# Mixing phase of the hybrid stick-breaking and RWKV-7 block: trimming the first and last chunk's work, moving the zeroing of the second score buffer, and computing the first gate unit inside the mixing loop

A Trainium2 kernel in raw Bass, reviewed for correctness before it was run.

## The reference

~~~python
import jax, jax.numpy as jnp
from jax import lax
import numpy as np
D_MODEL = 1024
BATCH = 1
SEQ = 512
DEPTH = 1
N_META = 16
HEAD_DIM = 64
SB_HEADS = D_MODEL // (2 * HEAD_DIM)
RW_HEADS = D_MODEL // (2 * HEAD_DIM)
SB_WIDTH = SB_HEADS * HEAD_DIM
RW_WIDTH = RW_HEADS * HEAD_DIM
DECAY_LORA = 64
AAA_LORA = 64
GATE_LORA = 128
RW_SHIFT_WIDTH = 3 * RW_WIDTH + DECAY_LORA + AAA_LORA + GATE_LORA
P_IN = 3 * SB_WIDTH + RW_SHIFT_WIDTH + 2 * D_MODEL
D_FF = -(-8 * D_MODEL // (3 * 256)) * 256
Q_BLOCK = 128
RMS_EPS = 1e-6
GN_EPS = 64e-5
kernel_name = 'hybrid_stickbreak_rwkv7_block'
def rms_norm(x, g):
    xf = x.astype(jnp.float32)
    y = xf * lax.rsqrt(jnp.mean(xf * xf, axis=-1, keepdims=True) + RMS_EPS)
    return (y * g.astype(jnp.float32)).astype(x.dtype)
def token_shift(p, mu):
    prev = jnp.pad(p, ((0, 0), (1, 0), (0, 0)))[:, :-1]
    return p + mu * (prev - p)
def sb_block(q_blk, q_pos, k, v):
    T = k.shape[2]
    z = jnp.einsum('bhqd,bhsd->bhqs', q_blk, k).astype(jnp.float32) * (HEAD_DIM ** -0.5)
    visible = jnp.arange(T)[None, :] < q_pos[:, None]
    neg_log_1m_beta = jnp.where(visible, jax.nn.softplus(z), 0.0)
    between = lax.cumsum(neg_log_1m_beta, axis=3, reverse=True) - neg_log_1m_beta
    weights = jnp.where(visible, jnp.exp(jax.nn.log_sigmoid(z) - between), 0.0)
    return jnp.einsum('bhqs,bhsd->bhqd', weights.astype(v.dtype), v)
def stick_breaking_attention(q, k, v):
    B, T, _ = q.shape
    S = T - N_META
    nb = S // Q_BLOCK
    to_heads = lambda t: t.reshape(B, T, SB_HEADS, HEAD_DIM).transpose(0, 2, 1, 3)
    q, k, v = to_heads(q), to_heads(k), to_heads(v)
    lead = sb_block(q[:, :, :N_META], jnp.arange(N_META), k, v)
    qb = q[:, :, N_META:].reshape(B, SB_HEADS, nb, Q_BLOCK, HEAD_DIM).transpose(2, 0, 1, 3, 4)
    starts = N_META + Q_BLOCK * jnp.arange(nb)
    body = lambda args: sb_block(args[0], args[1] + jnp.arange(Q_BLOCK), k, v)
    out = lax.map(body, (qb, starts))
    out = out.transpose(1, 2, 0, 3, 4).reshape(B, SB_HEADS, S, HEAD_DIM)
    o = jnp.concatenate([lead, out], axis=2)
    return o.transpose(0, 2, 1, 3).reshape(B, T, SB_WIDTH)
def rwkv7_scan(r, decay, k, v, kk, a):
    B, T, H, N = r.shape
    def step(S, inp):
        r_t, w_t, k_t, v_t, kk_t, a_t = inp
        sa = jnp.einsum('bhvk,bhk->bhv', S, -kk_t)
        S = (S * w_t[:, :, None, :] + sa[..., None] * (kk_t * a_t)[:, :, None, :]
             + v_t[..., None] * k_t[:, :, None, :])
        y = jnp.einsum('bhvk,bhk->bhv', S, r_t)
        return S, y
    xs = tuple(jnp.moveaxis(t, 1, 0) for t in (r, decay, k, v, kk, a))
    S0 = jnp.zeros((B, H, N, N), jnp.float32)
    _, ys = lax.scan(step, S0, xs)
    return jnp.moveaxis(ys, 0, 1)
def rwkv7_time_mix(r, k, v, xw, xa, xg, decay_up, decay_base, aaa_up, aaa_base, gate_up,
                   k_k, k_a, r_k, ln_gain, ln_bias):
    B, T, _ = r.shape
    f32 = jnp.float32
    heads = lambda t: t.astype(f32).reshape(B, T, RW_HEADS, HEAD_DIM)
    w_log = -jax.nn.softplus(-(decay_base + jnp.tanh(xw) @ decay_up)) - 0.5
    decay = jnp.exp(-jnp.exp(w_log.astype(f32)))
    a = jax.nn.sigmoid(aaa_base + xa @ aaa_up)
    g = jax.nn.sigmoid(xg) @ gate_up
    kk = heads(k * k_k)
    kk = kk / jnp.maximum(jnp.sqrt(jnp.sum(kk * kk, axis=-1, keepdims=True)), 1e-12)
    k = k * (1.0 + (a - 1.0) * k_a)
    rh, kh, vh, ah = heads(r), heads(k), heads(v), heads(a)
    y = rwkv7_scan(rh, heads(decay), kh, vh, kk, ah)
    mu = jnp.mean(y, axis=-1, keepdims=True)
    var = jnp.mean(jnp.square(y - mu), axis=-1, keepdims=True)
    y = ((y - mu) * lax.rsqrt(var + GN_EPS)).reshape(B, T, RW_WIDTH)
    y = y * ln_gain.astype(f32) + ln_bias.astype(f32)
    bonus = jnp.sum(rh * kh * r_k.astype(f32), axis=-1, keepdims=True) * vh
    y = (y + bonus.reshape(B, T, RW_WIDTH)) * g.astype(f32)
    return y.astype(r.dtype)
def setup_inputs(seed: int = 0) -> dict:
    key = jax.random.key(seed)
    ks = jax.random.split(key, 26)
    nrm = lambda k, shape, s: jax.random.normal(k, shape, jnp.float32) * s
    L = DEPTH
    return {
        'x': nrm(ks[0], (BATCH, SEQ, D_MODEL), 1.0),
        'meta_tokens': nrm(ks[1], (N_META, D_MODEL), 1.0),
        'norm_mix_pre': 1.0 + nrm(ks[2], (L, D_MODEL), 0.05),
        'norm_mix_post': 1.0 + nrm(ks[3], (L, D_MODEL), 0.05),
        'w_in': nrm(ks[4], (L, D_MODEL, P_IN), D_MODEL ** -0.5),
        'rw_shift_mu': jax.random.uniform(ks[5], (L, RW_SHIFT_WIDTH), jnp.float32),
        'rw_decay_up': nrm(ks[6], (L, DECAY_LORA, RW_WIDTH), 0.5 * DECAY_LORA ** -0.5),
        'rw_decay_base': jax.random.uniform(ks[7], (L, RW_WIDTH), jnp.float32, -6.0, -1.0),
        'rw_aaa_up': nrm(ks[8], (L, AAA_LORA, RW_WIDTH), AAA_LORA ** -0.5),
        'rw_aaa_base': nrm(ks[9], (L, RW_WIDTH), 0.1),
        'rw_gate_up': nrm(ks[10], (L, GATE_LORA, RW_WIDTH), GATE_LORA ** -0.5),
        'rw_k_k': 0.85 + nrm(ks[11], (L, RW_WIDTH), 0.1),
        'rw_k_a': 1.0 + nrm(ks[12], (L, RW_WIDTH), 0.1),
        'rw_r_k': nrm(ks[13], (L, RW_HEADS, HEAD_DIM), 0.1),
        'rw_ln_gain': 1.0 + nrm(ks[14], (L, RW_WIDTH), 0.05),
        'rw_ln_bias': nrm(ks[15], (L, RW_WIDTH), 0.02),
        'w_branch_sb': nrm(ks[16], (L, SB_WIDTH, D_MODEL), SB_WIDTH ** -0.5),
        'w_branch_rw': nrm(ks[17], (L, RW_WIDTH, D_MODEL), RW_WIDTH ** -0.5),
        'w_out': nrm(ks[18], (L, D_MODEL, D_MODEL), D_MODEL ** -0.5),
        'norm_ffn_pre': 1.0 + nrm(ks[19], (L, D_MODEL), 0.05),
        'norm_ffn_post': 1.0 + nrm(ks[20], (L, D_MODEL), 0.05),
        'w_ffn_gate': nrm(ks[21], (L, D_MODEL, D_FF), D_MODEL ** -0.5),
        'w_ffn_up': nrm(ks[22], (L, D_MODEL, D_FF), D_MODEL ** -0.5),
        'w_ffn_down': nrm(ks[23], (L, D_FF, D_MODEL), D_FF ** -0.5),
    }
def reference(x, meta_tokens, norm_mix_pre, norm_mix_post, w_in, rw_shift_mu, rw_decay_up,
              rw_decay_base, rw_aaa_up, rw_aaa_base, rw_gate_up, rw_k_k, rw_k_a, rw_r_k,
              rw_ln_gain, rw_ln_bias, w_branch_sb, w_branch_rw, w_out, norm_ffn_pre,
              norm_ffn_post, w_ffn_gate, w_ffn_up, w_ffn_down):
    B = x.shape[0]
    meta = jnp.broadcast_to(meta_tokens[None].astype(x.dtype), (B, N_META, D_MODEL))
    h = jnp.concatenate([meta, x], axis=1)
    cut = [3 * SB_WIDTH, 3 * SB_WIDTH + RW_SHIFT_WIDTH, 3 * SB_WIDTH + RW_SHIFT_WIDTH + D_MODEL]
    rw_cut = [RW_WIDTH, 2 * RW_WIDTH, 3 * RW_WIDTH, 3 * RW_WIDTH + DECAY_LORA,
              3 * RW_WIDTH + DECAY_LORA + AAA_LORA]
    for l in range(DEPTH):
        u = rms_norm(h, norm_mix_pre[l]) @ w_in[l]
        u_sb, u_rw, gate_sb, gate_rw = jnp.split(u, cut, axis=-1)
        sq, sk, sv = jnp.split(u_sb, 3, axis=-1)
        o_sb = stick_breaking_attention(sq, sk, sv)
        u_rw = token_shift(u_rw, rw_shift_mu[l])
        rr, rk, rv, rxw, rxa, rxg = jnp.split(u_rw, rw_cut, axis=-1)
        o_rw = rwkv7_time_mix(rr, rk, rv, rxw, rxa, rxg, rw_decay_up[l], rw_decay_base[l],
                              rw_aaa_up[l], rw_aaa_base[l], rw_gate_up[l], rw_k_k[l], rw_k_a[l],
                              rw_r_k[l], rw_ln_gain[l], rw_ln_bias[l])
        merged = (jax.nn.sigmoid(gate_sb) * (o_sb @ w_branch_sb[l])
                  + jax.nn.sigmoid(gate_rw) * (o_rw @ w_branch_rw[l]))
        h = h + rms_norm(merged @ w_out[l], norm_mix_post[l])
        f = rms_norm(h, norm_ffn_pre[l])
        f = (jax.nn.silu(f @ w_ffn_gate[l]) * (f @ w_ffn_up[l])) @ w_ffn_down[l]
        h = h + rms_norm(f, norm_ffn_post[l])
    return h[:, N_META:]
_drawn_inputs = setup_inputs
def setup_inputs(seed=0):
    import zlib
    import numpy as np
    out = dict(_drawn_inputs(seed))
    spreads = {}
    factors = {'rw_decay_up': 5.002, 'rw_aaa_base': 2.815, 'rw_ln_bias': 5.548}
    for name, (base, spread) in spreads.items():
        noise = np.random.default_rng([zlib.crc32(name.encode()), seed]).standard_normal(out[name].shape)
        drawn = base * np.exp(spread * noise) if base else spread * noise
        out[name] = __import__('jax').numpy.asarray(drawn.astype(out[name].dtype))
    for name, factor in factors.items():
        out[name] = (out[name] * factor).astype(out[name].dtype)
    return out
~~~

## The kernel before

This version passed the check below.

Parts that the change does not touch are left out, as marked.

~~~python
from contextlib import ExitStack
import concourse.bass as bass
from concourse import mybir
F32 = mybir.dt.float32
F32R = mybir.dt.float32r
U8 = mybir.dt.uint8
ALU = mybir.AluOpType
ACT = mybir.ActivationFunctionType
P = 128
D = 1024
SEQ = 512
META = 16
T = META + SEQ
HALF = T // 2
KT = D // P
HD = 64
PAIRS = 4
C = 64
PAD = C - META
NC_ = 1 + SEQ // C
TP = NC_ * C
LEVELS = 6
DFF = 2816
FT = DFF // P
QB = SEQ // P
RMS_EPS = 1e-6
GN_EPS = 64e-5
DEC = 0.6065306597126334
BIG_Z = 40.0
N_ZERO = 9
HIDDEN = -1e30
SQ, SK, SV, RR, RK, RV, XWA, XG, GSB, GRW = 0, 4, 8, 12, 16, 20, 24, 25, 26, 34
V_MU, V_DB, V_AB, V_KK, V_KA, V_RK, V_LG, V_LB = 0, 14, 18, 22, 26, 30, 34, 38
NVEC = 42
K_ID, K_TRI, K_CTRI, K_BLK, K_BDS, K_LE, K_RST = 0, 128, 256, 384, 512, 640, 704
NK = K_RST + T
NB = LEVELS * P
RAW = 4
SPL = 2
BLOCKS = (4, 0, 1, 2, 3)
ORDER = [("xwa", XWA, 0), ("xg", XG, 0)]
# ... lines 42 to 44 left out
N_IN = len(ORDER)
AHEAD = 3
MERGE = []
# ... lines 48 to 52 left out
U_MIX = N_IN
U_OUT = U_MIX + 3 * KT
U_FFN = U_OUT + KT
U_DOWN = U_FFN + 2 * FT
N_UNITS = U_DOWN + FT
N_FFN_LOOP = 2 * FT // RAW
assert U_FFN % SPL == 0 and 2 * FT % RAW == 0 and RAW % SPL == 0
PREP_PE = ["decay", "aaa", "norm"]
PREP_ACT = ["sig", "ksq", "aaa", "inc", "inv", "exc", "rnorm"]
PREP_DVE = ["csum", "max", "recip", "kkn", "a", "bneg", "b", "k_a", "kmod", "rk"]
PREP_POOL = ["csum_x", "kk", "chunk", "r", "k"]
INV_ITEMS = {"B": ([], [], [], ["b0", "b1"]),
# ... lines 65 to 68 left out
SEQ_ITEMS = {"K": ([], [], [], ["k0", "k1", "a0", "a1", "kh", "bh"]),
# ... lines 70 to 74 left out
ATT_ITEMS = {**{f"Q{_j}": ([f"Q{_j}"], [f"z{_j}"], [], [f"m{_j}"] if _j < 4 else []) for _j in range(5)},
# ... lines 76 to 82 left out
ITEMS = {"inv": INV_ITEMS, "seq": SEQ_ITEMS, "att": ATT_ITEMS}
POST_PE = ["mean0", "mean1", "var0", "var1", "gate0", "gate1"]
POST_ACT = ["sq0", "sq1", "sqrt0", "sqrt1", "hi0", "hi1"]
POST_DVE = ["centre0", "centre1", "var0", "recip0", "var1", "recip1"] + \
           ["norm0", "gain0", "norm1", "gain1", "out0", "out1"]
POST_POOL = ["bonus0", "bonus1", "lo0", "lo1"]
OUT_ORDER = (3, 0, 1, 2)
DOWN_ORDER = (2, 3, 0, 1)
# ... lines 91 to 97 left out
TAIL_FFN = ["silu", "act", "hi", "lo"]
TAIL_2_ACT = tail_steps([["sq", "root"]])
TAIL_2 = tail_steps([["rec", "z", "res"]])
FFN_AT = len(TAIL_1)
LAST_AT = FFN_AT + FT * len(TAIL_FFN)
def after(steps, n, step):
    return n * len(steps) + steps.index(step) + 1
def mixing_order():
# ... lines 106 to 129 left out
        lots = [[("inv", c, inverse[r - half * c]) for c in range(e, NC_, 2) if 0 <= r - half * c < len(inverse)]
                for e in range(2)] + [seq]
        for i, lot in enumerate(lots):
            order += lot
            upto = (3 * r + i + 1) * len(att) // (3 * rounds)
            order += att[taken:upto]
            taken = upto
    return order
MIXING = mixing_order()
MIX_PE, MIX_ACT, MIX_DVE, MIX_POOL = (
    [(kind, n, step) for kind, n, item in MIXING for step in ITEMS[kind][item][e]] for e in range(4))
def upto(steps, kind, n, step):
    return steps.index((kind, n, step)) + 1
def build(nc, x, meta, w_in, w_sb, w_rw, w_out, w_g, w_u, w_d, decay_up, aaa_up, gate_up,
          vecs, g_mix_pre, g_mix_post, g_ffn_pre, g_ffn_post, kf, kb, out):
    with ExitStack() as ctx:
        def sem(name):
            return ctx.enter_context(nc.semaphore(name))
        base = (nc.sbuf_base + 31) // 32 * 32
        end = nc.sbuf_usable_end
# ... lines 150 to 236 left out
        NS = 1280 + SEQ
# ... lines 238 to 277 left out
        psum = ctx.enter_context(nc.psum_tensor("psum", [P, 8, 512], F32))
        def bank(b, n=512):
            return psum[:, b, 0:n]
        def both(b):
            return psum[:, b:b + 2, 0:HALF]
        def halves(ap):
            return ap.rearrange("p (a b) -> p a b", a=2)
        def quads(b, n):
            return psum[:, b, 0:PAIRS * n].rearrange("p (q n) -> p q n", q=PAIRS)
        ident_in = sem("ident_in")
# ... lines 288 to 307 left out
        in_out = sem("in_out")
        sh_diff = sem("shift_diff")
        shifted = sem("shifted")
        lora_act = sem("lora_act")
        v_tp = sem("v_tp")
        v_out = sem("v_out")
        prep_pe, prep_act, prep_dve, prep_pool = (sem(f"prep_{e}") for e in ("pe", "act", "dve", "pool"))
        bonus_pe = sem("bonus_pe")
        bonus_dve = sem("bonus_dve")
        tri_ok = sem("tri_ok")
        mix_zero = sem("mix_zero")
        mix_pe, mix_act, mix_dve, mix_pool = (sem(f"mix_{e}") for e in ("pe", "act", "dve", "pool"))
        post_pe, post_act, post_dve, post_pool = (sem(f"post_{e}") for e in ("pe", "act", "dve", "pool"))
        osb_h = sem("osb_h")
        osb_l = sem("osb_l")
        gate_out = sem("gate_out")
        mrg_dve = sem("merge_dve")
        mrg_hi = sem("merge_hi")
        tail_act = sem("tail_act")
# ... lines 327 to 334 left out
        def tile_of(w, f):
            return w[:, f * P:(f + 1) * P].rearrange("(k p) n -> p k n", p=P)
        def raw3(u, k=KT):
            return raw[u % RAW][:, 0:k * P].rearrange("p (k n) -> p k n", k=k)
        def load_unit(sp, u):
            if u >= RAW:
                sp.wait_ge(w_split, u - RAW + 1)
            if u < U_MIX:
                sp.dma_start(raw3(u), tile_of(w_in, ORDER[u][1])).then_inc(w_in_raw[u % RAW], 16)
            elif u < U_OUT:
                kind, j = MERGE[u - U_MIX]
                if kind == "branch":
                    half = KT // 2
                    sp.dma_start(raw3(u)[:, 0:half], tile_of(w_sb, j)).then_inc(w_in_raw[u % RAW], 16)
                    sp.dma_start(raw3(u)[:, half:KT], tile_of(w_rw, j)).then_inc(w_in_raw[u % RAW], 16)
                else:
                    f = (GSB if kind == "gate_sb" else GRW) + j
# ... lines 352 to 362 left out
        def hi_unit(act, u):
            act.wait_ge(w_in_raw[u % RAW], landed(u))
            if u >= SPL:
                act.wait_ge(w_used, u - SPL + 1)
            nc.scalar.activation(w_hi[u % SPL][:], raw[u % RAW][:], ACT.Copy).then_inc(w_hi_done, 1)
        def lo_unit(dve, u):
            dve.wait_ge(w_hi_done, u + 1)
            nc.vector.tensor_sub(w_lo[u % SPL][:], raw[u % RAW][:],
                                 w_hi[u % SPL][:].bitcast(F32)).then_inc(w_split, 1)
        def products(u, w0, outs, xh, xl, kts, last=False):
            hi, lo = w_hi[u % SPL], w_lo[u % SPL]
# ... lines 374 to 382 left out
        WIDTH = [SEQ - P * j for j in range(QB)] + [SEQ]
        OFF = [sum(WIDTH[:j]) for j in range(QB + 1)]
        KEYS = [(META + P * j, P) for j in range(QB)] + [(0, META)]
        PART = (slice(0, NS // 2), slice(NS // 2, NS))
        I0, I1 = (0, 2), (1, 3)
        S0, S1 = 4, 5
        CBANK, QBANK = 6, 7
# ... lines 390 to 396 left out
        def _(sp):
# ... lines 398 to 418 left out
            with sp.Fori(0, N_FFN_LOOP) as i:
                for s in range(RAW):
                    sp.wait_ge(w_split, i * RAW + (U_FFN + s - RAW + 1))
                    f = i * (RAW // 2) + s // 2
                    w = (w_g, w_u)[s % 2]
# ... lines 424 to 434 left out
        def _(pool):
# ... lines 436 to 443 left out
            for p in range(PAIRS):
# ... lines 445 to 456 left out
                pool.wait_ge(prep_act, after(PREP_ACT, p, "inv"))
                g.tensor_tensor(kt[:, p, PAD:TP], kmod[:], p_inv[:], ALU.mult).then_inc(prep_pool, 1)
            pool.wait_ge(prep_pool, PAIRS * len(PREP_POOL))
            pool.wait_ge(bonus_dve, PAIRS)
            pool.wait_ge(prep_act, after(PREP_ACT, PAIRS - 1, "rnorm"))
            pool.wait_ge(v_tp, PAIRS)
            for t in (b_bd, k_bd, a_bd, bh_bd, kh_bd, v_bd, s_bd):
                g.memset(t[:], 0.0).then_inc(mix_zero, 1)
            g.memset(zs[0][:, OFF[4]:NS], 0.0).then_inc(mix_zero, 1)
            pool.wait_ge(w_used, N_IN)
            g.memset(zs[1][:, OFF[4]:NS], 0.0).then_inc(mix_zero, 1)
            pool.wait_ge(mix_zero, N_ZERO)
            steps = 0
            for kind, n, item in MIXING:
                if ITEMS[kind][item][3] and steps:
                    pool.wait_ge(mix_pool, steps)
                steps += len(ITEMS[kind][item][3])
                c = h = n
                e = c % 2
                if (kind, item) == ("inv", "B"):
                    if c:
                        pool.wait_ge(mix_pe, upto(MIX_PE, "inv", c - 1, "A"))
                    for i in range(2):
                        g.tensor_copy(top(b_bd, i), bt[i * C:(i + 1) * C, :, cols(c)]).then_inc(mix_pool, 1)
                if (kind, item) == ("inv", "A"):
                    if c >= 3:
                        pool.wait_ge(mix_pe, upto(MIX_PE, "seq", c - 3, "SA"))
                    g.tensor_copy(xt_bd[c % 3][:], ident.unsqueeze(1).to_broadcast([P, PAIRS, P])).then_inc(mix_pool, 1)
                if (kind, item) == ("seq", "K"):
                    pcb = pc[:, :, c:c + 1].to_broadcast([P, PAIRS, C])
                    if c:
                        pool.wait_ge(mix_pe, upto(MIX_PE, "seq", c - 1, "Z"))
                    for src, dst in ((kt, k_bd), (ar[:, 0], a_bd)):
                        for i in range(2):
                            g.tensor_copy(top(dst, i), src[i * C:(i + 1) * C, :, cols(c)]).then_inc(mix_pool, 1)
                    pool.wait_ge(mix_pool, upto(MIX_POOL, "seq", c, "a1"))
                    g.tensor_tensor(kt[:, :, cols(c)], kt[:, :, cols(c)], pcb, ALU.mult).then_inc(mix_pool, 1)
                    g.tensor_tensor(bt[:, :, cols(c)], bt[:, :, cols(c)], pcb, ALU.mult).then_inc(mix_pool, 1)
                if kind == "att" and item[0] == "Q" and item != "Q4":
                    j = int(item[1])
                    pool.wait_ge(mix_act, upto(MIX_ACT, "att", h, f"z{j}"))
                    d = zs[h % 2][:, OFF[j]:OFF[j] + P]
                    g.affine_select(out=d, in_=d, compare_op=ALU.is_gt, fill=HIDDEN, base=0,
                                    pattern=[[1, P]], channel_multiplier=-1).then_inc(mix_pool, 1)
            pool.wait_ge(osb_h, 1)
            g.tensor_sub(osb_lo[:], qT[:], osb_hi[:].bitcast(F32)).then_inc(osb_l, 1)
            for r in range(PAIRS // 2):
                for q in range(2):
# ... lines 505 to 515 left out
            for u in (U_FFN, U_FFN + 1):
                pool.wait_ge(w_hi_done, u + 1)
                g.tensor_sub(w_lo[u % SPL][:], raw[u % RAW][:], w_hi[u % SPL][:].bitcast(F32)).then_inc(w_split, 1)
        def late_items():
            gates = [m for m in MERGE if m[0] != "branch"][:2 * AHEAD]
# ... lines 521 to 526 left out
        LATE = late_items()
# ... lines 528 to 533 left out
        def _(act):
# ... lines 535 to 566 left out
            for u, (kind, f, p) in enumerate(ORDER):
# ... lines 568 to 578 left out
                elif kind == "sv":
                    if p >= 2:
                        act.wait_ge(v_tp, p - 1)
                    s_.activation(halves(vst[p % 2][:]), ps, ACT.Copy).then_inc(in_out, 1)
                else:
                    s_.activation(qT[:, p, :], bank(2 * (u % 2)), ACT.Copy, scale=HD ** -0.5).then_inc(in_out, 1)
                if u + 2 != U_MIX + 1:
                    hi_unit(act, u + 2)
# ... lines 587 to 594 left out
                if q in range(PAIRS) and step == 0:
                    act.wait_ge(prep_pe, after(PREP_PE, q, "decay"))
                    if q:
                        act.wait_ge(prep_dve, after(PREP_DVE, q - 1, "k_a"))
# ... lines 599 to 617 left out
                if 19 <= u < 23:
                    act.wait_ge(v_tp, u - 18)
                    o = u - 19
                    s_.activation(vtok[:, :, P * o:P * o + P], quads(4, P), ACT.Copy).then_inc(v_out, 1)
                    s_.activation(vmeta[:, P * o:P * o + P], psum[0:META, 5, 0:P], ACT.Copy).then_inc(v_out, 1)
            act.wait_ge(mix_zero, N_ZERO)
            for kind, n, s in MIXING:
                c = h = n
                e = c % 2
                if kind == "inv" and s[0] in "RW":
                    act.wait_ge(mix_pe, upto(MIX_PE, "inv", c, s))
                    dst, bnk = (x_bd[e], I1[e]) if s[0] == "R" else (w_bd[e], I0[e])
                    s_.activation(dst[:], quads(bnk, P), ACT.Copy).then_inc(mix_act, 1)
                if kind == "seq":
                    for name, it, bnk, dst in (("T0", "F", S1, bh_bd), ("T1", "T", S0, kh_bd)):
                        if s == it:
                            act.wait_ge(mix_pe, upto(MIX_PE, "seq", c, name))
                            for i in range(2):
                                s_.activation(top(dst, i), quads(bnk, P)[0:C, :, i * C:(i + 1) * C],
                                              ACT.Copy).then_inc(mix_act, 1)
                    for name, bnk, dst in (("Z", S0, z_bd), ("SA", S1, sa_bd)):
                        if s == name:
                            act.wait_ge(mix_pe, upto(MIX_PE, "seq", c, name))
                            s_.activation(dst[:], quads(bnk, P), ACT.Copy).then_inc(mix_act, 1)
                    if s == "S":
                        act.wait_ge(mix_pe, upto(MIX_PE, "seq", c, "OUT"))
                        s_.activation(ar[:, 0, :, cols(c)], quads(S0, C), ACT.Copy).then_inc(mix_act, 1)
                if kind == "att":
                    hp, hr = h // 2, h % 2
                    z_h = zs[h % 2]
                    if s[0] == "Q":
                        j = int(s[1])
                        rows = META if j == 4 else P
                        act.wait_ge(mix_pe, upto(MIX_PE, "att", h, s))
                        s_.activation(z_h[0:rows, OFF[j]:OFF[j] + WIDTH[j]], psum[0:rows, QBANK, 0:WIDTH[j]],
                                      ACT.Copy).then_inc(mix_act, 1)
                    if s[0] == "E":
                        act.wait_ge(mix_dve, upto(MIX_DVE, "att", h, f"min{s[1]}"))
                        part = sp_[:, PART[int(s[1])]]
                        s_.activation(part, part, ACT.Exp).then_inc(mix_act, 1)
                    if s[0] == "L":
                        act.wait_ge(mix_act, upto(MIX_ACT, "att", h, f"exp{s[1]}"))
                        part = sp_[:, PART[int(s[1])]]
                        s_.activation(part, part, ACT.Ln, bias=1.0).then_inc(mix_act, 1)
                    if s == "V1":
                        act.wait_ge(mix_dve, upto(MIX_DVE, "att", h, "s2"))
                        w = z_h[:, OFF[2]:OFF[4]]
                        s_.activation(w, w, ACT.Exp).then_inc(mix_act, 1)
                    if s == "V0":
                        act.wait_ge(mix_dve, upto(MIX_DVE, "att", h, "s0"))
                        w = z_h[:, 0:OFF[2]]
                        s_.activation(w, w, ACT.Exp).then_inc(mix_act, 1)
                        act.wait_ge(mix_dve, upto(MIX_DVE, "att", h, "s4"))
                        w = z_h[0:META, OFF[4]:NS]
                        s_.activation(w, w, ACT.Exp).then_inc(mix_act, 1)
                    if s == "O":
                        act.wait_ge(mix_pe, upto(MIX_PE, "att", h, "O"))
                        s_.activation(qT[hr * HD:(hr + 1) * HD, hp, :], psum[hr * HD:(hr + 1) * HD, QBANK, :],
                                      ACT.Copy).then_inc(mix_act, 1)
            for kind, i in LATE:
                if kind == "osb":
                    act.wait_ge(mix_act, len(MIX_ACT))
                    act.wait_ge(mix_pool, len(MIX_POOL))
                    act.wait_ge(mix_pe, len(MIX_PE))
                    hi_unit(act, U_MIX + 1)
# ... lines 683 to 694 left out
                if kind == "unit":
                    u = U_MIX + i
                    what, j = MERGE[i]
                    act.wait_ge(w_used, u + 1)
                    if what == "branch":
                        hi_unit(act, u + 2)
# ... lines 701 to 758 left out
        def _(dve):
# ... lines 760 to 796 left out
            for u, (kind, f, p) in enumerate(ORDER):
# ... lines 798 to 830 left out
                if q in range(PAIRS) and step == 2:
# ... lines 832 to 837 left out
                    dve.wait_ge(prep_dve, after(PREP_DVE, q, "bneg"))
                    v_.tensor_mul(bt[:, q, PAD:TP], bneg[:], p_inv[:]).then_inc(prep_dve, 1)
                    if q:
                        dve.wait_ge(prep_pool, after(PREP_POOL, q - 1, "k"))
# ... lines 842 to 847 left out
                    v_.scalar_tensor_tensor(rkp[:], rp[q % 2][:], vcol[:, V_RK + q:V_RK + q + 1], kmod[:],
                                            ALU.mult, ALU.mult).then_inc(prep_dve, 1)
            dve.wait_ge(mix_zero, N_ZERO)
            dve.wait_ge(w_split, U_MIX + 1)
            v_.tensor_copy(tri_r[:], consts[:, K_TRI:K_TRI + 2 * P]).then_inc(tri_ok, 1)
            def pairs_of(ap):
# ... lines 854 to 860 left out
            for kind, n, s in MIXING:
                c = h = n
                e = c % 2
                if kind == "inv" and s == "A":
                    dve.wait_ge(mix_pe, upto(MIX_PE, "inv", c, "A"))
                    ab, rb = quads(I0[e], P)[:, :, 0:C], quads(I0[e], P)[:, :, C:P]
                    v_.tensor_tensor(bd4(aab_bd[e]), twice(ab), mask4(bd_strict), ALU.mult).then_inc(mix_dve, 1)
                    dve.wait_ge(mix_pool, upto(MIX_POOL, "inv", c, "ixt"))
                    v_.copy_predicated(bd4(xt_bd[c % 3]), mask4(bytes_[:, 0:P]), twice(ab)).then_inc(mix_dve, 1)
                    v_.tensor_tensor(arb[c % 3][:], rb, pairs_of(st_le), ALU.mult).then_inc(mix_dve, 1)
                if kind == "inv" and s[0] == "Y":
                    dve.wait_ge(mix_pe, upto(MIX_PE, "inv", c, s))
                    m = int(s[1]) * P
                    v_.copy_predicated(xt_bd[c % 3][:], pairs_of(bytes_[:, m:m + P]), quads(I1[e], P)).then_inc(mix_dve, 1)
                if kind == "seq" and s == "F":
                    dve.wait_ge(mix_pe, upto(MIX_PE, "seq", c, "F"))
                    ak, rk = quads(S0, P)[:, :, 0:C], quads(S0, P)[:, :, C:P]
                    v_.tensor_tensor(bd4(aak_bd), twice(ak), mask4(bd_strict), ALU.mult).then_inc(mix_dve, 1)
                    v_.tensor_tensor(ark[:], rk, pairs_of(st_le), ALU.mult).then_inc(mix_dve, 1)
                if kind == "seq" and s == "T":
                    dve.wait_ge(mix_pe, upto(MIX_PE, "seq", c, "T2"))
                    for i in range(2):
                        v_.tensor_copy(top(v_bd, i), quads(S1, P)[0:C, :, i * C:(i + 1) * C]).then_inc(mix_dve, 1)
                if kind == "seq" and s == "SA":
                    dve.wait_ge(mix_pe, upto(MIX_PE, "seq", c, "SA"))
                    pcb = pc[:, :, c:c + 1].to_broadcast([P, PAIRS, P])
                    v_.tensor_tensor(z_bd[:], s_bd[:], pcb, ALU.mult).then_inc(mix_dve, 1)
                if kind == "seq" and s == "S":
                    dve.wait_ge(mix_pe, upto(MIX_PE, "seq", c, "S"))
                    dve.wait_ge(mix_dve, upto(MIX_DVE, "seq", c, "decay"))
                    v_.tensor_tensor(s_bd[:], quads(S1, P), z_bd[:], ALU.add).then_inc(mix_dve, 1)
                if kind == "att" and s == "M":
                    dve.wait_ge(mix_act, upto(MIX_ACT, "att", h, "z4"))
                    dve.wait_ge(mix_pool, upto(MIX_POOL, "att", h, "m3"))
                    if h:
                        dve.wait_ge(mix_pe, upto(MIX_PE, "att", h - 1, "C4"))
                    for i in (1, 0):
                        v_.tensor_scalar(sp_[:, PART[i]], zs[h % 2][:, PART[i]], BIG_Z, None,
                                         ALU.min).then_inc(mix_dve, 1)
                if kind == "att" and s[0] == "L":
                    dve.wait_ge(mix_act, upto(MIX_ACT, "att", h, f"ln{s[1]}"))
                    part = PART[int(s[1])]
                    v_.tensor_tensor(sp_[:, part], sp_[:, part], zs[h % 2][:, part], ALU.max).then_inc(mix_dve, 1)
                if kind == "att" and s[0] == "H":
                    part = PART[int(s[1])]
                    dve.wait_ge(mix_dve, upto(MIX_DVE, "att", h, f"max{s[1]}"))
                    v_.tensor_copy(sp_hi[:, part], sp_[:, part]).then_inc(mix_dve, 1)
                    dve.wait_ge(mix_dve, upto(MIX_DVE, "att", h, f"hi{s[1]}"))
                    v_.tensor_sub(sp_lo[:, part], sp_[:, part], sp_hi[:, part].bitcast(F32)).then_inc(mix_dve, 1)
                if kind == "att" and s[0] == "C":
# ... lines 911 to 916 left out
            for kind, i in LATE:
                if kind == "osb":
                    lo_unit(dve, U_MIX + 1)
                if kind == "mean":
                    for q in range(2):
                        dve.wait_ge(post_pe, after(POST_PE, i, f"mean{q}"))
                        y = y_of(2 * i + q)
                        v_.scalar_tensor_tensor(y, bank(4 + q), -1.0 / HD, y, ALU.mult, ALU.add).then_inc(post_dve, 1)
                if kind == "var":
                    for q in range(2):
                        dve.wait_ge(post_pe, after(POST_PE, i, f"var{q}"))
                        if i:
                            dve.wait_ge(post_act, after(POST_ACT, i - 1, f"sqrt{q}"))
                        v_.tensor_scalar(yvar[q][:], bank(6 + q), 1.0 / HD, GN_EPS, ALU.mult, ALU.add).then_inc(post_dve, 1)
                        dve.wait_ge(post_dve, after(POST_DVE, i, f"var{q}"))
                        v_.reciprocal(yrec[q][:], yvar[q][:]).then_inc(post_dve, 1)
# ... lines 933 to 1023 left out
        def _(pe):
# ... lines 1025 to 1042 left out
            for u, (kind, f, p) in enumerate(ORDER):
                pe.wait_ge(w_split, u + 1)
                if u >= 2:
                    pe.wait_ge(in_out, u - 1)
                b = 2 * (u % 2)
                if kind == "sq":
                    outs = [(bank(b), (META, T))]
                else:
                    outs = [(bank(b, HALF), (0, HALF)), (bank(b + 1, HALF), (HALF, T))]
                products(u, 0, outs, h_hi, h_lo, range(KT)).then_inc(w_used, 1)
                q, step = divmod(u - 5, 4)
                hv = ((0, HALF), (HALF, T))
# ... lines 1055 to 1079 left out
                if 19 <= u < 23:
                    o = u - 19
                    pe.wait_ge(in_out, u)
                    if o == 0:
                        pe.wait_ge(prep_dve, after(PREP_DVE, PAIRS - 1, "max"))
                    else:
                        pe.wait_ge(v_out, 2 * o)
                    for b4 in range(QB):
                        t_.transpose(quads(4, P)[:, b4, :], vst[o % 2][:, META + P * b4:META + P * b4 + P], ident)
                    t_.transpose(psum[0:META, 5, 0:P], vst[o % 2][:, 0:META], ident).then_inc(v_tp, 1)
            pe.wait_ge(in_out, N_IN)
            pe.wait_ge(v_out, 2 * PAIRS)
            pe.wait_ge(prep_dve, PAIRS * len(PREP_DVE))
            pe.wait_ge(bonus_dve, PAIRS)
            pe.wait_ge(mix_zero, N_ZERO)
            def pairs(outs, terms):
                for p in range(PAIRS):
                    for i, (w, m) in enumerate(terms):
                        mm = t_.matmul(outs[:, p, :], w(p), m(p), start=(i == 0), stop=(i == len(terms) - 1))
                return mm
            def whole(t):
                return lambda p: t[:, p, :]
            LAST = LEVELS - 1
            pe.wait_ge(tri_ok, 1)
            for kind, n, s in MIXING:
                c = h = n
                e = c % 2
                at_c = lambda t: lambda p: t[:, p, cols(c)]
                a_and_r = lambda p: ar[:, :, p, cols(c)]
                if kind == "inv" and s == "A":
                    pe.wait_ge(mix_pool, upto(MIX_POOL, "inv", c, "b1"))
                    if c >= 2:
                        pe.wait_ge(mix_act, upto(MIX_ACT, "inv", c - 2, f"w{LAST}"))
                    pairs(quads(I0[e], P), [(whole(b_bd), a_and_r)]).then_inc(mix_pe, 1)
                if kind == "inv" and s[0] == "R":
                    pe.wait_ge(mix_dve, upto(MIX_DVE, "inv", c, f"xt{s[1]}"))
                    for p in range(PAIRS):
                        mm = t_.transpose(quads(I1[e], P)[:, p, :], xt_bd[c % 3][:, p, :], ident)
                    mm.then_inc(mix_pe, 1)
                if kind == "inv" and s[0] == "W":
                    j = int(s[1])
                    pe.wait_ge(mix_act, upto(MIX_ACT, "inv", c, f"x{j - 1}"))
                    if j == 1:
                        pe.wait_ge(mix_dve, upto(MIX_DVE, "inv", c, "arb"))
                    pairs(quads(I0[e], P), [(whole(aab_bd[e]), whole(x_bd[e]))]).then_inc(mix_pe, 1)
                if kind == "inv" and s[0] == "Y":
                    pe.wait_ge(mix_act, upto(MIX_ACT, "inv", c, f"w{s[1]}"))
                    pairs(quads(I1[e], P), [(whole(w_bd[e]), whole(xt_bd[c % 3]))]).then_inc(mix_pe, 1)
                if kind == "seq" and s in ("F", "T"):
                    if s == "F":
                        pe.wait_ge(mix_pool, upto(MIX_POOL, "seq", c, "k1"))
                        if c:
                            pe.wait_ge(mix_act, upto(MIX_ACT, "seq", c - 1, "out"))
                        pairs(quads(S0, P), [(whole(k_bd), a_and_r)]).then_inc(mix_pe, 1)
                        pe.wait_ge(mix_pool, upto(MIX_POOL, "seq", c, "bh"))
                        if c:
                            pe.wait_ge(mix_dve, upto(MIX_DVE, "seq", c - 1, "s"))
                        turns = ((bt, S1),)
                    else:
                        pe.wait_ge(mix_dve, upto(MIX_DVE, "seq", c, "ark"))
                        turns = ((kt, S0), (vv, S1))
                    for src, bnk in turns:
                        if src is vv:
                            pe.wait_ge(mix_act, upto(MIX_ACT, "seq", c, "bh1"))
                        for p in range(PAIRS):
                            mm = t_.transpose(quads(bnk, P)[0:C, p, :], src[:, p, cols(c)], ident)
                        mm.then_inc(mix_pe, 1)
                if kind == "seq" and s == "Z":
                    pe.wait_ge(mix_act, upto(MIX_ACT, "seq", c, "kh1"))
                    pe.wait_ge(mix_dve, upto(MIX_DVE, "seq", c, "v1"))
                    pairs(quads(S0, P), [(whole(a_bd), whole(s_bd)), (whole(aak_bd), whole(v_bd))]).then_inc(mix_pe, 1)
                if kind == "seq" and s == "SA":
                    pe.wait_ge(mix_act, upto(MIX_ACT, "seq", c, "z"))
                    pe.wait_ge(mix_dve, upto(MIX_DVE, "inv", c, f"xt{LAST}"))
                    pairs(quads(S1, P), [(whole(xt_bd[c % 3]), whole(z_bd))]).then_inc(mix_pe, 1)
                if kind == "seq" and s == "S":
                    pe.wait_ge(mix_act, upto(MIX_ACT, "seq", c, "sa"))
                    r_c = lambda p: ar[:, 1, p, cols(c)]
                    pairs(quads(S0, C), [(whole(s_bd), r_c), (whole(v_bd), whole(ark)),
                                         (whole(sa_bd), whole(arb[c % 3]))]).then_inc(mix_pe, 1)
                    pairs(quads(S1, P), [(whole(bh_bd), whole(sa_bd)), (whole(kh_bd), whole(v_bd))]).then_inc(mix_pe, 1)
                if kind == "att":
                    hp, hr = h // 2, h % 2
                    rows = slice(hr * HD, (hr + 1) * HD)
                    if s[0] == "Q":
                        j = int(s[1])
                        k0, kn = KEYS[j]
                        if j:
                            pe.wait_ge(mix_act, upto(MIX_ACT, "att", h, f"z{j - 1}"))
                        elif h >= 2:
                            pe.wait_ge(mix_act, upto(MIX_ACT, "att", h - 2, "o"))
                        elif h:
                            pe.wait_ge(mix_act, upto(MIX_ACT, "att", 0, "z4"))
                        t_.matmul(psum[0:kn, QBANK, 0:WIDTH[j]], kT[rows, hp, k0:k0 + kn],
                                  qT[rows, hp, SEQ - WIDTH[j]:SEQ], start=True, stop=True).then_inc(mix_pe, 1)
                    if s[0] == "C":
# ... lines 1176 to 1181 left out
                        if j == 3:
                            pe.wait_ge(mix_dve, upto(MIX_DVE, "att", h, "lo1"))
                        else:
                            i = 0 if j == 4 else j + 1
                            pe.wait_ge(mix_dve, upto(MIX_DVE, "att", h, f"s{i}"))
                            ones_times(P, P, P, i, False, False)
                        kn = KEYS[j][1]
                        ones_times(kn, kn, 0, j, j == 3, j == 4).then_inc(mix_pe, 1)
                    if s == "O":
                        ps = psum[rows, QBANK, :]
                        z_h = zs[h % 2]
                        pe.wait_ge(mix_act, upto(MIX_ACT, "att", h, "wm"))
                        vc = slice(h * HD, (h + 1) * HD)
                        t_.matmul(ps, vmeta[:, vc], z_h[0:META, OFF[4]:NS], start=True, stop=False)
# ... lines 1196 to 1199 left out
            for kind, i in LATE:
                if kind == "osb":
                    pe.wait_ge(mix_act, len(MIX_ACT))
                    pe.wait_ge(mix_dve, len(MIX_DVE))
                if kind == "mean":
                    for q in range(2):
                        if i:
                            pe.wait_ge(post_dve, after(POST_DVE, i - 1, f"out{q}"))
                        t_.matmul(bank(4 + q), blk, y_of(2 * i + q), start=True, stop=True).then_inc(post_pe, 1)
                if kind == "var":
                    for q in range(2):
                        pe.wait_ge(post_act, after(POST_ACT, i, f"sq{q}"))
                        t_.matmul(bank(6 + q), blk, ysq[q][:], start=True, stop=True).then_inc(post_pe, 1)
                if kind == "gate":
                    for q in range(2):
                        pe.wait_ge(post_dve, after(POST_DVE, i, f"centre{q}"))
                        f0 = (2 * i + q) * P
                        t_.matmul(bank(4 + q), gup[:, f0:f0 + P], sg[:, META:T], start=True, stop=True).then_inc(post_pe, 1)
                if kind == "unit":
                    u = U_MIX + i
                    what, j = MERGE[i]
                    pe.wait_ge(w_split, u + 1)
                    if what == "branch":
                        if j == 0:
                            pe.wait_ge(osb_l, 1)
                            pe.wait_ge(post_dve, 2 * len(POST_DVE))
                            pe.wait_ge(post_pool, 2 * len(POST_POOL))
                        if j >= 2:
                            pe.wait_ge(mrg_dve, 4 * (j - 2) + 2)
                        b = 2 + 2 * (j % 2)
                        products(u, 0, [(bank(b), (0, SEQ))], osb_hi, osb_lo, range(PAIRS))
                        products(u, PAIRS, [(bank(b + 1), (0, SEQ))], orw_hi, orw_lo, range(PAIRS)).then_inc(w_used, 1)
                    else:
                        n = gate_no(i)
                        if n >= 2:
                            pe.wait_ge(gate_out, n - 1)
                        products(u, 0, [(bank(n % 2), (META, T))], h_hi, h_lo, range(KT)).then_inc(w_used, 1)
            def token_major(u0, n, hi, lo, order, before):
                early, late = order[:2], order[2:]
# ... lines 1239 to 1241 left out
                for k, b in turns:
                    if b == order[0]:
                        pe.wait_ge(w_split, u0 + k + 1)
                    before(k, b)
                    x_w = ((hi, w_hi[(u0 + k) % SPL]), (hi, w_lo[(u0 + k) % SPL]), (lo, w_hi[(u0 + k) % SPL]))
# ... lines 1247 to 1250 left out
                    if b == order[-1]:
                        mm.then_inc(w_used, 1)
                    elif k == n - 1:
                        mm.then_inc(blocks_done, 1)
            def merged(k, b):
                if b == 3:
                    pe.wait_ge(mrg_dve, 4 * (k + 1))
                if k == 0 and b in (1, 2):
                    pe.wait_ge(mrg_dve, 4 * (KT - 3 + b) + 2)
            def activated(k, b):
                if k == 0 and b == 2:
                    pe.wait_ge(tail_dve, FFN_AT + (FT - 2) * len(TAIL_FFN))
                if k == 0 and b == 0:
                    pe.wait_ge(tail_dve, LAST_AT)
            pe.wait_ge(gate_out, 2 * KT)
            token_major(U_OUT, KT, mg_hi, mg_lo, OUT_ORDER, merged)
            for n, b in enumerate(OUT_ORDER):
# ... lines 1268 to 1300 left out
def kernel(**inputs):
# ... lines 1302 to 1317 left out
    args = [nc.dram_tensor(f"in_{n}", v.shape, mybir.dt.from_np(v.dtype), kind="ExternalInput").ap()
            for n, v in arrays.items()]
    out = nc.dram_tensor("out", (SEQ, D), F32, kind="ExternalOutput").ap()
# ... lines 1321 to 1324 left out
~~~

## The change

The change shortens the critical path around the mixing phase. The last chunk no longer computes the state update that nobody reads, so its transposes, evacuations, decay and `kh`/`bh` scalings leave the step lists, and the first chunk skips products with the all-zero state. The zero fill of `zs[1]` moves behind the first head's scores under its own semaphore `zero_1`, so mixing can start before the last input unit is drained. The product of the first gate unit is issued by the PE right after the last chunk's `SA`, while the PE would otherwise wait.

~~~diff
--- before.py
+++ after.py
@@ -26,9 +26,9 @@
 RMS_EPS = 1e-6
 GN_EPS = 64e-5
 DEC = 0.6065306597126334
 BIG_Z = 40.0
-N_ZERO = 9
+N_ZERO = 8
 HIDDEN = -1e30
 SQ, SK, SV, RR, RK, RV, XWA, XG, GSB, GRW = 0, 4, 8, 12, 16, 20, 24, 25, 26, 34
 V_MU, V_DB, V_AB, V_KK, V_KA, V_RK, V_LG, V_LB = 0, 14, 18, 22, 26, 30, 34, 38
 NVEC = 42
@@ -135,10 +135,13 @@
             order += att[taken:upto]
             taken = upto
     return order
 MIXING = mixing_order()
+LAST_C = NC_ - 1
+LEFT_OUT = [("seq", LAST_C, s) for s in ("T0", "T1", "S", "bh0", "bh1", "kh0", "kh1", "decay", "s", "kh", "bh")]
 MIX_PE, MIX_ACT, MIX_DVE, MIX_POOL = (
-    [(kind, n, step) for kind, n, item in MIXING for step in ITEMS[kind][item][e]] for e in range(4))
+    [(kind, n, step) for kind, n, item in MIXING for step in ITEMS[kind][item][e] if (kind, n, step) not in LEFT_OUT]
+    for e in range(4))
 def upto(steps, kind, n, step):
     return steps.index((kind, n, step)) + 1
 def build(nc, x, meta, w_in, w_sb, w_rw, w_out, w_g, w_u, w_d, decay_up, aaa_up, gate_up,
           vecs, g_mix_pre, g_mix_post, g_ffn_pre, g_ffn_post, kf, kb, out):
@@ -313,8 +316,9 @@
         v_out = sem("v_out")
         prep_pe, prep_act, prep_dve, prep_pool = (sem(f"prep_{e}") for e in ("pe", "act", "dve", "pool"))
         bonus_pe = sem("bonus_pe")
         bonus_dve = sem("bonus_dve")
+        zero_1 = sem("zero_1")
         tri_ok = sem("tri_ok")
         mix_zero = sem("mix_zero")
         mix_pe, mix_act, mix_dve, mix_pool = (sem(f"mix_{e}") for e in ("pe", "act", "dve", "pool"))
         post_pe, post_act, post_dve, post_pool = (sem(f"post_{e}") for e in ("pe", "act", "dve", "pool"))
@@ -462,16 +466,14 @@
             pool.wait_ge(v_tp, PAIRS)
             for t in (b_bd, k_bd, a_bd, bh_bd, kh_bd, v_bd, s_bd):
                 g.memset(t[:], 0.0).then_inc(mix_zero, 1)
             g.memset(zs[0][:, OFF[4]:NS], 0.0).then_inc(mix_zero, 1)
-            pool.wait_ge(w_used, N_IN)
-            g.memset(zs[1][:, OFF[4]:NS], 0.0).then_inc(mix_zero, 1)
             pool.wait_ge(mix_zero, N_ZERO)
             steps = 0
             for kind, n, item in MIXING:
                 if ITEMS[kind][item][3] and steps:
                     pool.wait_ge(mix_pool, steps)
-                steps += len(ITEMS[kind][item][3])
+                steps += sum((kind, n, s) in MIX_POOL for s in ITEMS[kind][item][3])
                 c = h = n
                 e = c % 2
                 if (kind, item) == ("inv", "B"):
                     if c:
@@ -488,11 +490,17 @@
                         pool.wait_ge(mix_pe, upto(MIX_PE, "seq", c - 1, "Z"))
                     for src, dst in ((kt, k_bd), (ar[:, 0], a_bd)):
                         for i in range(2):
                             g.tensor_copy(top(dst, i), src[i * C:(i + 1) * C, :, cols(c)]).then_inc(mix_pool, 1)
+                    if c == LAST_C:
+                        continue
                     pool.wait_ge(mix_pool, upto(MIX_POOL, "seq", c, "a1"))
                     g.tensor_tensor(kt[:, :, cols(c)], kt[:, :, cols(c)], pcb, ALU.mult).then_inc(mix_pool, 1)
                     g.tensor_tensor(bt[:, :, cols(c)], bt[:, :, cols(c)], pcb, ALU.mult).then_inc(mix_pool, 1)
+                if (kind, n, item) == ("att", 0, "Q4"):
+                    pool.wait_ge(w_used, N_IN)
+                    g.memset(zs[1][:, OFF[4]:NS], 0.0).then_inc(zero_1, 1)
+                    pool.wait_ge(zero_1, 1)
                 if kind == "att" and item[0] == "Q" and item != "Q4":
                     j = int(item[1])
                     pool.wait_ge(mix_act, upto(MIX_ACT, "att", h, f"z{j}"))
                     d = zs[h % 2][:, OFF[j]:OFF[j] + P]
@@ -629,9 +637,9 @@
                     dst, bnk = (x_bd[e], I1[e]) if s[0] == "R" else (w_bd[e], I0[e])
                     s_.activation(dst[:], quads(bnk, P), ACT.Copy).then_inc(mix_act, 1)
                 if kind == "seq":
                     for name, it, bnk, dst in (("T0", "F", S1, bh_bd), ("T1", "T", S0, kh_bd)):
-                        if s == it:
+                        if s == it and c != LAST_C:
                             act.wait_ge(mix_pe, upto(MIX_PE, "seq", c, name))
                             for i in range(2):
                                 s_.activation(top(dst, i), quads(bnk, P)[0:C, :, i * C:(i + 1) * C],
                                               ACT.Copy).then_inc(mix_act, 1)
@@ -648,8 +656,10 @@
                     if s[0] == "Q":
                         j = int(s[1])
                         rows = META if j == 4 else P
                         act.wait_ge(mix_pe, upto(MIX_PE, "att", h, s))
+                        if h == 1:
+                            act.wait_ge(zero_1, 1)
                         s_.activation(z_h[0:rows, OFF[j]:OFF[j] + WIDTH[j]], psum[0:rows, QBANK, 0:WIDTH[j]],
                                       ACT.Copy).then_inc(mix_act, 1)
                     if s[0] == "E":
                         act.wait_ge(mix_dve, upto(MIX_DVE, "att", h, f"min{s[1]}"))
@@ -880,13 +890,13 @@
                 if kind == "seq" and s == "T":
                     dve.wait_ge(mix_pe, upto(MIX_PE, "seq", c, "T2"))
                     for i in range(2):
                         v_.tensor_copy(top(v_bd, i), quads(S1, P)[0:C, :, i * C:(i + 1) * C]).then_inc(mix_dve, 1)
-                if kind == "seq" and s == "SA":
+                if kind == "seq" and s == "SA" and c != LAST_C:
                     dve.wait_ge(mix_pe, upto(MIX_PE, "seq", c, "SA"))
                     pcb = pc[:, :, c:c + 1].to_broadcast([P, PAIRS, P])
                     v_.tensor_tensor(z_bd[:], s_bd[:], pcb, ALU.mult).then_inc(mix_dve, 1)
-                if kind == "seq" and s == "S":
+                if kind == "seq" and s == "S" and c != LAST_C:
                     dve.wait_ge(mix_pe, upto(MIX_PE, "seq", c, "S"))
                     dve.wait_ge(mix_dve, upto(MIX_DVE, "seq", c, "decay"))
                     v_.tensor_tensor(s_bd[:], quads(S1, P), z_bd[:], ALU.add).then_inc(mix_dve, 1)
                 if kind == "att" and s == "M":
@@ -1086,13 +1096,14 @@
                         pe.wait_ge(v_out, 2 * o)
                     for b4 in range(QB):
                         t_.transpose(quads(4, P)[:, b4, :], vst[o % 2][:, META + P * b4:META + P * b4 + P], ident)
                     t_.transpose(psum[0:META, 5, 0:P], vst[o % 2][:, 0:META], ident).then_inc(v_tp, 1)
-            pe.wait_ge(in_out, N_IN)
+            pe.wait_ge(in_out, N_IN - 1)
             pe.wait_ge(v_out, 2 * PAIRS)
             pe.wait_ge(prep_dve, PAIRS * len(PREP_DVE))
             pe.wait_ge(bonus_dve, PAIRS)
             pe.wait_ge(mix_zero, N_ZERO)
+            pe.wait_ge(w_split, U_MIX + 1)
             def pairs(outs, terms):
                 for p in range(PAIRS):
                     for i, (w, m) in enumerate(terms):
                         mm = t_.matmul(outs[:, p, :], w(p), m(p), start=(i == 0), stop=(i == len(terms) - 1))
@@ -1107,8 +1118,10 @@
                 at_c = lambda t: lambda p: t[:, p, cols(c)]
                 a_and_r = lambda p: ar[:, :, p, cols(c)]
                 if kind == "inv" and s == "A":
                     pe.wait_ge(mix_pool, upto(MIX_POOL, "inv", c, "b1"))
+                    if c == 1:
+                        pe.wait_ge(in_out, N_IN)
                     if c >= 2:
                         pe.wait_ge(mix_act, upto(MIX_ACT, "inv", c - 2, f"w{LAST}"))
                     pairs(quads(I0[e], P), [(whole(b_bd), a_and_r)]).then_inc(mix_pe, 1)
                 if kind == "inv" and s[0] == "R":
@@ -1130,34 +1143,40 @@
                         pe.wait_ge(mix_pool, upto(MIX_POOL, "seq", c, "k1"))
                         if c:
                             pe.wait_ge(mix_act, upto(MIX_ACT, "seq", c - 1, "out"))
                         pairs(quads(S0, P), [(whole(k_bd), a_and_r)]).then_inc(mix_pe, 1)
-                        pe.wait_ge(mix_pool, upto(MIX_POOL, "seq", c, "bh"))
-                        if c:
-                            pe.wait_ge(mix_dve, upto(MIX_DVE, "seq", c - 1, "s"))
-                        turns = ((bt, S1),)
+                        turns = ((bt, S1),) if c != LAST_C else ()
+                        if turns:
+                            pe.wait_ge(mix_pool, upto(MIX_POOL, "seq", c, "bh"))
+                            if c:
+                                pe.wait_ge(mix_dve, upto(MIX_DVE, "seq", c - 1, "s"))
                     else:
                         pe.wait_ge(mix_dve, upto(MIX_DVE, "seq", c, "ark"))
-                        turns = ((kt, S0), (vv, S1))
+                        turns = ((kt, S0), (vv, S1)) if c != LAST_C else ((vv, S1),)
                     for src, bnk in turns:
-                        if src is vv:
+                        if src is vv and c != LAST_C:
                             pe.wait_ge(mix_act, upto(MIX_ACT, "seq", c, "bh1"))
                         for p in range(PAIRS):
                             mm = t_.transpose(quads(bnk, P)[0:C, p, :], src[:, p, cols(c)], ident)
                         mm.then_inc(mix_pe, 1)
                 if kind == "seq" and s == "Z":
-                    pe.wait_ge(mix_act, upto(MIX_ACT, "seq", c, "kh1"))
+                    if c != LAST_C:
+                        pe.wait_ge(mix_act, upto(MIX_ACT, "seq", c, "kh1"))
                     pe.wait_ge(mix_dve, upto(MIX_DVE, "seq", c, "v1"))
-                    pairs(quads(S0, P), [(whole(a_bd), whole(s_bd)), (whole(aak_bd), whole(v_bd))]).then_inc(mix_pe, 1)
+                    pairs(quads(S0, P), [(whole(a_bd), whole(s_bd)), (whole(aak_bd), whole(v_bd))][0 if c else 1:]).then_inc(mix_pe, 1)
                 if kind == "seq" and s == "SA":
                     pe.wait_ge(mix_act, upto(MIX_ACT, "seq", c, "z"))
                     pe.wait_ge(mix_dve, upto(MIX_DVE, "inv", c, f"xt{LAST}"))
                     pairs(quads(S1, P), [(whole(xt_bd[c % 3]), whole(z_bd))]).then_inc(mix_pe, 1)
+                    if c == LAST_C:
+                        products(U_MIX, 0, [(bank(0), (META, T))], h_hi, h_lo, range(KT)).then_inc(w_used, 1)
                 if kind == "seq" and s == "S":
                     pe.wait_ge(mix_act, upto(MIX_ACT, "seq", c, "sa"))
                     r_c = lambda p: ar[:, 1, p, cols(c)]
                     pairs(quads(S0, C), [(whole(s_bd), r_c), (whole(v_bd), whole(ark)),
-                                         (whole(sa_bd), whole(arb[c % 3]))]).then_inc(mix_pe, 1)
+                                         (whole(sa_bd), whole(arb[c % 3]))][0 if c else 1:]).then_inc(mix_pe, 1)
+                    if c == LAST_C:
+                        continue
                     pairs(quads(S1, P), [(whole(bh_bd), whole(sa_bd)), (whole(kh_bd), whole(v_bd))]).then_inc(mix_pe, 1)
                 if kind == "att":
                     hp, hr = h // 2, h % 2
                     rows = slice(hr * HD, (hr + 1) * HD)
@@ -1217,8 +1236,10 @@
                         t_.matmul(bank(4 + q), gup[:, f0:f0 + P], sg[:, META:T], start=True, stop=True).then_inc(post_pe, 1)
                 if kind == "unit":
                     u = U_MIX + i
                     what, j = MERGE[i]
+                    if i == 0:
+                        continue
                     pe.wait_ge(w_split, u + 1)
                     if what == "branch":
                         if j == 0:
                             pe.wait_ge(osb_l, 1)
~~~

## The check

The check is the build for the chip, then a run in the instruction-level simulator with its race detector on. The run must end, and the outputs must be finite and agree with the reference within bounds. The ways it can end:

A. it passes
B. a data race: two accesses to the same memory (SBUF, PSUM or DRAM) that nothing orders, a PSUM bank conflict among them
C. a semaphore race: a wait that different increments can meet, or an increment or clear that is not ordered with a wait and can change what the wait sees
D. deadlock or hang: instructions wait on each other for ever, whether the build finds the cycle, the simulator stops, or the run times out
E. NaN or inf turns up in an output or on the way
F. wrong values: finite, but they differ from the reference by more than the check allows
G. a read of memory that was never written or still holds another tile's data, or an access out of bounds
H. the build refuses the kernel: no space, an operand or instruction that the hardware rules do not allow, or a check of the builder such as low-precision accumulation
I. the chip stops the program with an error

## The review, before the run

**Step lists against increments, chunk 8 (`LAST_C`).**
- PE gives F, T2, Z, SA and OUT. T0, T1 and S are gone from both the list and the code.
- ACT drops bh0/bh1/kh0/kh1, and DVE drops decay and s.
- Pool stops after a1, and `steps` counts only what is in `MIX_POOL`.
- Every `upto` on a removed step is guarded, so no lookup fails and no count is short.

**Zero fills.** Seven block tiles plus `zs[0]` make 8, equal to `N_ZERO`. `zs[1]` is filled after `pool.wait_ge(w_used, N_IN)`. ACT waits on `zero_1` before head 1's scores, and DVE's M waits on z4, so the padded rows are written before they are read. The wait depends only on the input phase, so there is no cycle.

**Banks.**
- Unit 24 used bank 0 and unit 25 bank 2. `in_out >= N_IN - 1` frees bank 0. The new `in_out >= N_IN` at `c == 1` comes before the first mixing write to bank 2.
- The early gate product writes bank 0 after SA(8), which waits for xt5 of chunk 8. Y5 already waited for w5, the last ACT read of bank 0. Safe.
- S1 for T2(8): the dropped wait on s(7) is covered by `ark` of chunk 8, which is later in DVE order.
- S0 for Z(8): `v1` follows `ark`. Safe.

**Early gate unit.** `w_hi[0]`/`w_lo[0]` hold unit 26, ordered by the new `w_split` wait. `w_used` becomes 27 once, and LATE skips unit 0. The evacuation still waits for `w_used, u + 1`.

**First chunk.** The slices `[0 if c else 1:]` drop only zero terms, and `start` comes from `enumerate`, so accumulation still starts correctly.

**`a_bd` in the last chunk (least trust).** Pool's K writes k0, k1, a0, a1 and formerly kh, bh. PE's F waits only for `upto(MIX_POOL, "seq", c, "k1")`, the second of these. What made a0 and a1 visible to the PE was the later wait for `"bh"`, which sat before the T0 transposes. It now stands under `if turns:`, and `turns` is `()` for chunk 8.

Z(8) still multiplies `(whole(a_bd), whole(s_bd))`. Its remaining wait is `v1`. That leads to T2, `ark` and F, and from there back only to k1. No ACT step in the mixing loop waits on `mix_pool`.

The only other route is DVE's M, which waits for m3. It would need a Q3 item placed after K(8) and its M before T(8). Attention items are spread to the end of the rounds. The last head still has about fifteen items from M onward, while chunk 8's K falls in roughly the last nine rounds. Its masks therefore very likely precede K(8) on Pool, so nothing later on `mix_pool` reaches the PE in time.

So the Pool writes a0/a1 to `a_bd` and the PE read in Z(8) appear unordered. The same gap leaves Pool's read of `ar[:, 0]` for a0/a1 unordered with ACT's `out` write into `ar[:, 0, :, cols(c)]`. Pool probably finishes first in time, so values would look right; a detector that goes by semaphore order would still report it.

**`tri_r`.** DVE copies it after `mix_zero` and `w_split >= U_MIX + 1`. `mix_zero` used to imply `w_used >= N_IN` and no longer does, and `w_split` 27 implies only `w_used` 25. If `tri_r` shares bytes with the weight slot of unit 25, the copy races with the PE's products. The shown sizes allow it: 2048 words in `w_hi[1]` plus `w_lo[1]`, against 1792 for `zs[1]` and 256 for `tri_r`. The allocation is not shown. Pool's early `xt_bd` writes lost the same implied order.

**Numerics.** No formula changes; only unused results and zero products are removed.

Chances: A 15%, B 74%, C 3%, D 2%, E 1%, F 2%, G 2%, H 1%, I 0%.
Forecast: B.

## The result

The version failed with a data race.

~~~text
RaceCondition: Single-core race (core 0)
READ(a_bd_124) without proper synchronization with prior op WRITE(a_bd_124) which is Pool instruction #153, but this READ is only synchronized with Pool instructions through #152.
Prior Instruction I-780 :  PL TensorCopy out=[dt.float32@a_bd_124_set:[[512, 64], [128, 4], [1, 64]]] in=[dt.float32@a_r_68_set+512:[[4608, 64], [576, 4], [1, 64]]]  update:S[mix_pool]++1
Current Instruction I-5890 :  PE Matmult wait:S[mix_dve]>=217 out=[dt.float32@psum_set+2048:[[4096, 128], [1, 128]]] in=[dt.float32@s_bd_132_set:[[512, 128], [1, 128]], dt.float32@a_bd_124_set:[[512, 128], [1, 128]]] start_tensor_calc=True stop_tensor_calc=False tile_size=(128, 128) tile_position=(0, 0) 
~~~

## The repair

A later version passed the same check. Against the failing version:

~~~diff
--- before.py
+++ after.py
@@ -1156,18 +1156,19 @@
                         if src is vv and c != LAST_C:
                             pe.wait_ge(mix_act, upto(MIX_ACT, "seq", c, "bh1"))
                         for p in range(PAIRS):
                             mm = t_.transpose(quads(bnk, P)[0:C, p, :], src[:, p, cols(c)], ident)
                         mm.then_inc(mix_pe, 1)
                 if kind == "seq" and s == "Z":
                     if c != LAST_C:
                         pe.wait_ge(mix_act, upto(MIX_ACT, "seq", c, "kh1"))
                     pe.wait_ge(mix_dve, upto(MIX_DVE, "seq", c, "v1"))
+                    pe.wait_ge(mix_pool, upto(MIX_POOL, "seq", c, "a1"))
                     pairs(quads(S0, P), [(whole(a_bd), whole(s_bd)), (whole(aak_bd), whole(v_bd))][0 if c else 1:]).then_inc(mix_pe, 1)
                 if kind == "seq" and s == "SA":
                     pe.wait_ge(mix_act, upto(MIX_ACT, "seq", c, "z"))
                     pe.wait_ge(mix_dve, upto(MIX_DVE, "inv", c, f"xt{LAST}"))
                     pairs(quads(S1, P), [(whole(xt_bd[c % 3]), whole(z_bd))]).then_inc(mix_pe, 1)
                     if c == LAST_C:
                         products(U_MIX, 0, [(bank(0), (META, T))], h_hi, h_lo, range(KT)).then_inc(w_used, 1)
                 if kind == "seq" and s == "S":
                     pe.wait_ge(mix_act, upto(MIX_ACT, "seq", c, "sa"))
~~~

## Why

**The lines.** Pool's `K` item issues four copies in one run, k0, k1, a0 and a1:

`for src, dst in ((kt, k_bd), (ar[:, 0], a_bd)):`

In the earlier version it then issued `kh` and `bh`. Before its product, PE's `F` waits on this counter only for the second of these steps:

`pe.wait_ge(mix_pool, upto(MIX_POOL, "seq", c, "k1"))`

`F` reads `k_bd`, so k1 is enough for it. The reader of `a_bd` is `Z`, through `(whole(a_bd), whole(s_bd))`, and `Z` had no wait on `mix_pool` of its own. It was covered by the wait for `"bh"`, which stood in `F` before the `bt` transposes. `bh` comes after a1 on the same counter, so that wait also covered both writes to `a_bd`.

The change removes `kh` and `bh` from the last chunk. With `turns = ((bt, S1),) if c != LAST_C else ()`, the `"bh"` wait falls under `if turns:` and disappears for chunk 8. The removed wait named `bh`, but it also protected `a_bd`. Chunks 0 to 7 keep it.

**The message.** The prior write reads `a_r_68_set+512` on 64 partitions. `cols(c)` is 64 columns wide and 8 · 64 = 512, so this is chunk 8. Its source and destination carry no partition offset, so it is the `i = 0` copy, a0. The copy just before it in Pool's order is k1. That gives the tool's numbers: the write is #153 and the PE is synchronised "through #152".

The current instruction writes `psum_set+2048`. A bank holds 512 words and 4 · 512 = 2048, so this is `S0`. Its operands are `s_bd` and `a_bd`, with start set and stop clear: the first product of `Z`, pair 0. Its wait, `S[mix_dve]>=217`, is the remaining wait for `v1`. That wait leads back through T2, `ark` and F to k1 and no further along Pool's stream. The tool also settles that no other step, such as a mask seen through DVE's `M`, brought a later Pool instruction to the PE.

**The repair.** It adds one line in `Z`:

`pe.wait_ge(mix_pool, upto(MIX_POOL, "seq", c, "a1"))`

This is a real wait on the producer's own counter, placed before the read, so it cures the race and does more than quiet the checker. Since a1 follows a0, one wait covers both halves of `a_bd`. It does work only for chunk 8; for chunks 0 to 7 the `"bh"` wait already implies it.

By the code it also orders a second pair. Pool's a0 and a1 read `ar[:, 0]` at the chunk's columns, and ACT later overwrites those columns with `out`, after waiting for PE's `OUT`. `OUT` follows `Z` on the PE, so those reads now come first. The run stopped at the first race, so no report for this pair was shown.

**Other parts of the change.** The moved `zs[1]` fill with `zero_1`, the early gate product, the trimmed state update and the skipped zero products all stand unchanged in the version that passed. The moved `zs[1]` fill, the early gate product and the skipped zero products did not cause this failure. The same holds for the order of `tri_r` and the early `xt_bd` writes: that passing run reported nothing there. The left-out allocation does not show whether they share bytes with a live buffer.

The runs do not show whether the simulated values were wrong. The race was reported first.

## On a chip

The hazard is real on a chip: the Trainium skill's "Trainium Architecture — The Big Picture" says the engines run in parallel and only semaphores order them, so `Z` of chunk 8 could read chunk 7's values still in `a_bd` and give finite wrong results for the last chunk. By the code, `F`, the `ark` step, the `vv` transposes and the two `v_bd` copies lie between k1 and that read, so two short Pool copies would probably finish in time. No chip run is shown.

## The review in hindsight

The review forecast B and named the tile, the chunk, the producer and the reader that the tool reported. The deciding step was to ask what besides its name the dropped `"bh"` wait had protected: "What made a0 and a1 visible to the PE was the later wait for `"bh"`". It then followed the remaining `v1` wait back to k1.

Two weaknesses remain. The review called DVE's `M` the only other route, but PE's wait for `b1` and DVE's wait for `ixt` also bring Pool's count to other engines, and it did not rule them out by name. It also placed the last head's masks by estimate ("very likely"), because part of `mixing_order` is left out. The tool's "#152" settles both.

The `tri_r` suspicion was stated as conditional on the allocation. The repaired version passed with those lines unchanged.

## What to carry to other kernels

When a step and the wait on it are removed, list every earlier step on the same counter that the wait also covered, and find each one's reader. Here, in chunk 8, the wait for `bh` was the only thing that ordered the writes to `a_bd` before `Z`. A special first or last trip needs its own walk from each read back to its write, since the other trips may keep the wait. The repair's form does not lean on a wait meant for another step: the reader waits, on the producer's own counter, for that producer's last write to the buffer. Writes by other engines and later overwrites of the buffer still need their own check.
